# A change to a kernel

A Trainium2 kernel in raw Bass. Each change is traced through the code before it is run; then its result is given, and at the end why.

## The inputs

From the reference program:

~~~python
D_MODEL = 1024
BATCH = 1
SEQ = 256
DEPTH = 2
EPS = 1e-6
ROPE_THETA = 10000.0
D_FF = 2816
CONV_K = 4
BLOCK = 128
D_MIX = 2 * D_MODEL
SSD_WIDTH = D_MIX // 2
SSD_HEAD_DIM = 64
SSD_HEADS = SSD_WIDTH // SSD_HEAD_DIM
SSD_GROUPS = 2
SSD_STATE = 128
SSD_CONV_DIM = SSD_WIDTH + 2 * SSD_GROUPS * SSD_STATE
SSD_CHUNK = 128
ML_WIDTH = D_MIX - SSD_WIDTH
ML_HEADS = 4
ML_V_DIM = ML_WIDTH // ML_HEADS
ML_QK_DIM = ML_V_DIM // 2
ML_CHUNK = 128
HY_SPLITS = (SSD_WIDTH, SSD_CONV_DIM, SSD_HEADS, ML_HEADS * ML_QK_DIM, ML_HEADS * ML_QK_DIM,
             ML_WIDTH, ML_WIDTH, ML_HEADS, ML_HEADS)
HY_IN = sum(HY_SPLITS)
ATT_HEAD_DIM = 64
ATT_HEADS = D_MODEL // ATT_HEAD_DIM
IDX_HEADS = ATT_HEADS // 2
IDX_DIM = ATT_HEAD_DIM
TOPK_MAX = 256
SA_SPLITS = (ATT_HEADS * ATT_HEAD_DIM, ATT_HEAD_DIM, ATT_HEAD_DIM, IDX_HEADS * IDX_DIM, IDX_DIM, IDX_HEADS)
SA_IN = sum(SA_SPLITS)
N_EVEN = (DEPTH + 1) // 2
N_ODD = DEPTH // 2
GRID_W = 64
NA_HEADS = 8
NA_HEAD_DIM = 64
def setup_inputs(seed=0):
    out = dict(first_inputs(seed))
    for name, value in second_inputs(seed + 1).items():
        if name != "x":
            out[name + "_2"] = value
    return out
def setup_inputs(seed=0):
    import zlib
    import numpy as np
    out = dict(_drawn_inputs(seed))
    spreads = {}
    factors = {'hy_conv_b': 2.89,
     'hy_d_skip': 3.611,
     'hy_igate_bias': 64.0,
     'hy_mlstm_norm': 3.438,
     'sa_q_norm': 8.0,
     'sa_k_norm': 8.0,
     'na_q_norm_2': 8.0,
     'na_k_norm_2': 8.0,
     'na_rpb_2': 5.971,
     'gla_gf_up_2': 2.669,
     'gla_gf_bias_2': 22.546,
     'gla_gb_bias_2': 43.04,
     'gla_out_norm_2': 3.886,
     'mla_cq_norm_2': 8.0,
     'mla_ckv_norm_2': 8.0,
     'mla_q_norm_2': 8.0,
     'mla_k_norm_2': 8.0,
     'ffn2_norm_2': 2.696,
     'gla_gb_up_2': 8.0}
    for name, (base, spread) in spreads.items():
        noise = np.random.default_rng([zlib.crc32(name.encode()), seed]).standard_normal(out[name].shape)
        drawn = base * np.exp(spread * noise) if base else spread * noise
        out[name] = __import__('jax').numpy.asarray(drawn.astype(out[name].dtype))
    for name, factor in factors.items():
        out[name] = (out[name] * factor).astype(out[name].dtype)
    return out
~~~

## The kernel

This version passes the check below. Parts that the changes do not touch are left out, as marked.

~~~python
from contextlib import ExitStack
import concourse.bass as bass
import numpy as np
from concourse import mybir
F32 = mybir.dt.float32
F32R = mybir.dt.float32r
BF16 = mybir.dt.bfloat16
I32 = mybir.dt.int32
ALU = mybir.AluOpType
ACT = mybir.ActivationFunctionType
AX = mybir.AxisListType
P = 128
S = 256
TT = S // P
D = 1024
KD = D // P
FF = 2816
DEPTH = 2
EPS = 1e-6
NEG = -1e30
TAKEN_KEY = -3e38
# ... lines 22 to 25 left out
COLS = 256
# ... lines 27 to 34 left out
ML_H = 4
# ... lines 36 to 46 left out
SA_H, SA_IH, SA_D = 16, 8, 64
SA_IN = SA_H * SA_D + 2 * SA_D + SA_IH * SA_D + SA_D + SA_IH
SA_K, SA_V, SA_QI = 1024, 1088, 1152
SA_KI, SA_WI = SA_QI + SA_IH * SA_D, SA_QI + SA_IH * SA_D + SA_D
SA_TILES = (4, 5, 6, 0, 1, 2, 3)
SA_W = [min(COLS, SA_IN - i * COLS) for i in SA_TILES]
SA_ROW = P + S
# ... lines 54 to 59 left out
MLA_H, MLA_NOPE, MLA_R, MLA_DV = 4, 128, 64, 128
# ... lines 61 to 68 left out
G_CW, G_CB, G_SSD, G_ML, G_GLA, G_CQ, G_CKV = 96, 144, 156, 164, 172, 174, 178
# ... lines 70 to 75 left out
C_ID, C_CAUS_T, C_INV = 0, 128, 256
# ... lines 77 to 86 left out
def constants():
# ... lines 88 to 99 left out
    for at, m in ((C_LE, i <= j), (C_GT, i > j), (C_GE, i >= j), (C_LT, i < j)):
        c[:, at:at + P] = same & m
    half = MLA_R // 2
# ... lines 103 to 111 left out
        self.at = {}
    def __call__(self, sem, n=1):
        self.at[sem.name] = self.at.get(sem.name, 0) + n
# ... lines 115 to 117 left out
        self.next, self.uses, self.filled = 0, [0] * 4, [0] * 4
    def take(self, by_piece=False):
        b = self.next
        self.next = (b + 1) % 4
        self.uses[b] += 1
        self.filled[b] += not by_piece
        return b
class Thread:
    def __init__(self, e, step):
        self.e, self.step = e, step
        self.see, self.banks, self.piece = Tally(), Banks(), 0
    def link(self, ins):
        ins.then_inc(self.step, 1)
        self.e.wait_ge(self.step, self.see(self.step))
    def done(self, ins, sem):
        ins.then_inc(sem, 1)
        self.e.wait_ge(sem, self.see(sem))
def two_blocks(nc, A, out):
    with ExitStack() as ctx:
        def sb(name, shape, dt=F32, where=ctx):
            return where.enter_context(nc.sbuf_tensor(name, shape, dt))
        def sem(name):
            return ctx.enter_context(nc.semaphore(name))
        xT = sb("xT", [P, KD, S])
        hT = sb("hT", [P, 2, KD, S], F32R)
# ... lines 143 to 146 left out
        parts = (part_hi, part_lo)
# ... lines 148 to 154 left out
        gated_room = ctx.enter_context(nc.sbuf_tensor("gated_room", [P, 2048], F32))
# ... lines 156 to 165 left out
        squares = sb("squares", [P, 2048])
# ... lines 167 to 173 left out
        stat = sb("stat", [P, 4, 32])
# ... lines 175 to 177 left out
        acc = ctx.enter_context(nc.psum_tensor("acc", [P, 4, 512], F32))
        bank = ctx.enter_context(nc.psum_tensor("bank", [P, 4, 512], F32))
# ... lines 180 to 186 left out
        ctx.enter_context(nc.sbuf_tensor("later_room", [P, TT * SSD_W + ML_H * S], F32))
# ... lines 188 to 219 left out
        with ExitStack() as m:
# ... lines 221 to 224 left out
            with ExitStack() as g:
                sa = sb("sa", [P, TT, SA_IN], where=g)
                sa_kd = sb("sa_kd", [P, TT, 2, P], where=g)
                sa_qT = sb("sa_qT", [P, 8, S], where=g)
                sa_kT = sb("sa_kT", [P, 1, S], where=g)
                sa_qiT = sb("sa_qiT", [P, 4, S], where=g)
                sa_kiT = sb("sa_kiT", [P, 1, S], where=g)
                sa_sc = sb("sa_sc", [P, SA_ROW], where=g)
                sa_m8 = sb("sa_m8", [P, TT, 8], where=g)
                sa_bias = sb("sa_bias", [P, SA_ROW], F32R, where=g)
                sa_ident = sb("sa_ident", [P, P], F32R, where=g)
                sa_index = sb("sa_index", [P, SA_IH, SA_ROW], where=g)
# ... lines 237 to 243 stand in the diff
            z = sb("z", [P, TT, Z_IN], where=m)
            mix = sb("mix", [P, TT, D], where=m)
            gt = sb("gt", [P, TT, D], where=m)
# ... lines 247 to 274 left out
            a_in = squares[:, 1024:2048].rearrange("p (h a n) -> p h a n", h=GLA_H, a=TT)
# ... lines 276 to 282 left out
        x_in = [sem(f"x_in{i}") for i in range(2)]
        sa_score, sa_max, sa_exp, sa_norm = sem("sa_score_full"), sem("sa_max_ready"), sem("sa_exp_ready"), sem("sa_norm_ready")
        sa_flip, sa_flipped, sa_value = sem("sa_flip_full"), sem("sa_flipped"), sem("sa_value_full")
# ... lines 286 to 291 stand in the diff
            sem("na_flip_full"), sem("na_flipped"), sem("na_value_full"), sem("na_out_hi"), sem("na_out_lo"))
        na_src, mla_src, c_squares, c_roots = sem("na_src"), sem("mla_src"), sem("c_squares"), sem("c_roots")
        gl_in, gl_log, gl_decays = sem("gl_in"), sem("gl_log"), sem("gl_decays")
# ... lines 295 to 317 left out
        norm_src, squares_ready = sem("norm_src"), sem("squares_ready")
        flip_src = sem("flip_src")
# ... lines 320 to 324 left out
        ident = const[:, C_ID:C_ID + P]
# ... lines 326 to 344 left out
        def claim(t, by_piece=False):
# ... lines 346 to 370 left out
        def split_hi(t, n, i=None):
            if n < len(PIECES):
                size = PIECES[n]
                t.e.wait_ge(raw_in[n % SLOTS], later(16 * (n // SLOTS + 1), i, 16 * LOOP // SLOTS))
                t.e.activation(part_hi[:, n % SLOTS, 0:size], raw[:, n % SLOTS, 0:size], ACT.Copy).then_inc(hi_ready, 1)
        def split_lo(t, n, i=None):
            if n < len(PIECES):
                size = PIECES[n]
                t.e.wait_ge(hi_ready, later(n + 1, i, LOOP))
                t.e.tensor_tensor(part_lo[:, n % SLOTS, 0:size], raw[:, n % SLOTS, 0:size],
                                  part_hi[:, n % SLOTS, 0:size].bitcast(F32), ALU.subtract).then_inc(lo_ready, 1)
        def next_hi(t):
            t.piece += 1
            split_hi(t, t.piece - 1 + LEAD)
# ... lines 385 to 456 left out
        def down_tile(pe, rows_hl, moving, d, first, last):
            for g, w in PASSES:
                mm = pe.matmul(acc[:, d // 2, (d % 2) * S:(d % 2 + 1) * S], rows_hl(w)[:, d * P:(d + 1) * P], moving(g),
                               start=(first and d % 2 == 0 and g + w == 0), stop=(last and g == 1),
                               skip_group_check=True)
            return mm
        def ffn_down(pe, c, s, first=False, last=False):
# ... lines 464 to 667 left out
        def root_vector(t, total, d, last_factor=False):
            dve = t.e
            o, n = total.offset % 32, total.shape[-1]
            v, y, w = (stat[:, j, o:o + n] for j in (1, 2, 3))
            t.link(dve.tensor_scalar(v, total, 1.0 / d, EPS, ALU.mult, ALU.add))
            t.link(dve.tensor_scalar(y.bitcast(I32), v.bitcast(I32), -0.5, float(0x5f3759df), ALU.mult, ALU.add))
            def weight():
                if n == 1:
                    t.link(dve.scalar_tensor_tensor(w, y, y, v, ALU.mult, ALU.mult))
                else:
                    t.link(dve.tensor_tensor(w, y, y, ALU.mult))
                    t.link(dve.tensor_tensor(w, w, v, ALU.mult))
            weight()
            t.link(dve.scalar_tensor_tensor(total, w, 0.375, w, ALU.mult, ALU.mult))
            t.link(dve.scalar_tensor_tensor(total, w, -1.25, total, ALU.mult, ALU.add))
            t.link(dve.scalar_tensor_tensor(y, total, 1.875, y, ALU.add, ALU.mult))
            weight()
            t.link(dve.tensor_scalar(w, w, -0.5, 1.5, ALU.mult, ALU.add))
            if last_factor:
                return y, w
            t.link(dve.tensor_tensor(y, y, w, ALU.mult))
            return y
# ... lines 690 to 711 left out
        def flip_tensor(t, src, n, rows_out=P, order=None):
            pe, out = t.e, []
            pe.wait_ge(flip_src, t.see(flip_src))
            for k0 in range(0, n, 2):
                b = claim(t)
                out.append((taken[b], t.banks.uses[b]))
                for k in range(k0, min(k0 + 2, n)):
                    for a in range(TT):
                        o = (k - k0) * S + a * P
                        mm = pe.transpose(bank[0:rows_out, b, o:o + P], src(k, a), ident if order is None else order)
                mm.then_inc(full[b], 1)
            return out
# ... lines 724 to 742 left out
        def flip_scalar(t, dst, n, scale=None, rows_out=P):
# ... lines 744 to 754 left out
        def flip_vector(t, dst, n, scale=None, rows_out=P):
# ... lines 756 to 759 left out
        def split_flip_scalar(t, dst, n, scale=None):
# ... lines 761 to 768 left out
        def split_flip_vector(t, dst, n, scale=None, signal=True):
# ... lines 770 to 782 left out
        def project_tensor(t, widths, feature_major=False, h_waits=None, root=False):
            pe = t.e
            for i, w in enumerate(widths):
                s = arrived(t)
                b = claim(t, by_piece=True)
                for a in range(2):
                    def product(k, p, q, first, last):
                        if feature_major:
                            return pe.matmul(bank[:, b, a * S:(a + 1) * S], slot_cols(s, q)[:, k, a * P:(a + 1) * P],
                                             hT[:, p, k, :], start=first, stop=last)
                        return pe.matmul(bank[:, b, a * COLS:a * COLS + w], hT[:, p, k, a * P:(a + 1) * P],
                                         slot_cols(s, q, w)[:, k, :], start=first, stop=last)
                    if h_waits and a == 0:
                        for ks, low in ((range(0, 6), False), (range(0, 4), True), (range(6, KD), False), (range(4, KD), True)):
                            for k in ks:
                                h_waits[low](k)
                                if low:
                                    mm = product(k, 1, 0, False, k == KD - 1)
                                else:
                                    product(k, 0, 0, k == 0, False)
                                    product(k, 0, 1, False, False)
                    else:
                        for k in range(KD):
                            for p, q in PASSES:
                                mm = product(k, p, q, k == 0 and p + q == 0, k == KD - 1 and p == 1)
                    if root and i == 1 and a == 0:
                        root_col_tensor(t)
                mm.then_inc(piece_done, 1)
                if root and i == 1:
                    root_row_tensor(t)
                h_waits = None
# ... lines 814 to 830 left out
        def project_rows_vector(t, dsts, scale=1.0):
# ... lines 832 to 880 left out
        def out_piece(t, actT, k0, first=False, last=False):
# ... lines 882 to 892 left out
            def evicted(b):
                return taken[b], t.banks.uses[b]
# ... lines 895 to 1028 left out
            def values(c, heads):
                for h in heads:
                    b = claim(t)
                    mm = pe.matmul(bank[:, b, 0:ML_VA], ml_decay[:, h // 2, h % 2 * S + c * P:h % 2 * S + (c + 1) * P],
                                   mv[:, c, h, :], start=True, stop=(c == 0))
                    if c:
                        mm = pe.matmul(bank[:, b, 0:ML_VA], qw[:, h, :], cst[:, h, :], start=False, stop=True)
                    mm.then_inc(full[b], 1)
# ... lines 1037 to 1075 left out
        def hybrid_scalar(t):
# ... lines 1077 to 1168 left out
            def values(c, heads):
                for h in heads:
                    b = filled(t)
                    act.activation(hm[:, c, h, :], bank[:, b, 0:ML_VA], ACT.Copy)
                    if c:
                        act.wait_ge(*squared[h])
                    squared.append((taken[b], t.banks.uses[b]))
                    act.activation(junk[:, h, :], bank[:, b, 0:ML_V], ACT.Square,
                                   accum_out=stat[:, 0, 8 + c * ML_H + h:9 + c * ML_H + h]).then_inc(taken[b], 1)
            def squares_of(g):
                act.wait_ge(hy_gated, g + 1)
                for a in range(TT):
                    ins = act.activation(zg[:, a, g * 512:(g + 1) * 512], xs[:, a, g * 512:(g + 1) * 512], ACT.Square,
                                         accum_out=stat[:, 0, 2 * a + g:2 * a + g + 1])
                ins.then_inc(hy_squares, 1)
# ... lines 1184 to 1207 left out
        def hybrid_vector(t):
            dve = t.e
            r = lambda n, k=SSD_H: hrow[0:k, n, :]
            def evicted(b):
                return taken[b], t.banks.uses[b]
# ... lines 1213 to 1232 left out
            first = []
# ... lines 1234 to 1303 left out
            def take():
                b = t.banks.take()
                return evicted(b)
# ... lines 1307 to 1371 left out
            dve.tensor_tensor(kw[:, :, :], bank_of(b).rearrange("p (h n) -> p h n", h=ML_H),
                              cols[:, 0, 56:60].unsqueeze(2).to_broadcast([P, ML_H, P]), ALU.mult).then_inc(taken[b], 1)
# ... lines 1374 to 1398 left out
            dve.sem_inc(hy_roots, 1)
# ... lines 1400 to 1438 left out
        SA_PARTS = ((0, 0, P), (1, P, S))
        def index_tensor(t, h0):
            pe, made = t.e, []
            for h in range(h0, h0 + 4):
                b = claim(t)
                r = 64 * (h % 2)
                for a, o, n in SA_PARTS:
# ... lines 1446 to 1450 left out
        def out_rows_tensor(t, k0):
            pe = t.e
            s = arrived(t)
            for d in range(KD):
                for k in (k0, k0 + 1):
# ... lines 1456 to 1464 stand in the diff
        def out_rows_tail(t):
            pe = t.e
            s = arrived(t)
# ... lines 1468 to 1474 stand in the diff
            mm.then_inc(piece_done, 1)
        def sparse_tensor(t):
            pe = t.e
            all_taken(t)
            project_tensor(t, SA_W[0:4], h_waits=hT_waits(t), root=True)
            index_in = flip_tensor(t, lambda k, a: sa[:, a, SA_QI + k * P:SA_QI + (k + 1) * P], 4)
            index_in += flip_tensor(t, lambda k, a: sa_kd[:, a, 1, :], 1)
            project_tensor(t, SA_W[4:5])
# ... lines 1483 to 1487 left out
            pe.matmul(acc[:, 2, 0:SA_ROW], sa_ident[:, :], sa_bias[:, :], start=True, stop=False, skip_group_check=True)
            pe.wait_ge(sa_diag_made, 1)
            for h in range(SA_IH):
                pe.wait_ge(*made[h])
                for a, o, n in SA_PARTS:
# ... lines 1493 to 1560 stand in the diff
                r = 64 * (h % 2)
                return lambda part: dst[r:r + 64, part, h // 2, :], r, 64
            return at
        def head_views(ap, at, heads, d=64):
            v = ap[:, :, at:at + heads * d].rearrange("p a (h d) -> p a h d", d=d)
            return v
        def index_scalar(t, h0):
            for h in range(h0, h0 + 4):
                b = filled(t)
                t.e.activation(sa_index[:, h, :], bank[:, b, 0:SA_ROW], ACT.Relu,
                               scale=float(SA_IH) ** -0.5 * float(SA_D) ** -0.5).then_inc(taken[b], 1)
        def flip_scaled_scalar(t, dst, n, scale=1.0):
            for k0 in range(0, n, 2):
                m = min(2, n - k0)
                b = filled(t)
                t.e.activation(dst[:, k0:k0 + m, :], bank[:, b, 0:m * S].rearrange("p (k s) -> p k s", s=S), ACT.Copy,
                               scale=scale).then_inc(taken[b], 1)
        def head_root(h):
            return stat[:, 2, 16 * (h // 8):16 * (h // 8) + 16].rearrange("p (a n) -> p n a", a=TT)[:, h % 8, :]
        def sparse_scalar(t):
            act = t.e
            tiles = [sa[:, :, i * COLS:i * COLS + w] for i, w in zip(SA_TILES, SA_W)]
# ... lines 1583 to 1591 left out
            def squares_of(tile, at):
                return act.activation(squares[:, 0:1024].rearrange("p (a n d) -> p a n d", a=TT, d=64)[:, :, at:at + 4, :],
                                      tile.rearrange("p a (n d) -> p a n d", d=64), ACT.Square)
# ... lines 1595 to 1606 left out
            act.activation(squares[:, 1024:1024 + TT * 64].rearrange("p (a d) -> p a d", a=TT), sa[:, :, SA_K:SA_K + 64],
                           ACT.Square).then_inc(squares_ready, 1)
            diagonals(0)
            first = out_of(3)
            flip_scaled_scalar(t, sa_qiT, 4)
            flip_scaled_scalar(t, sa_kiT, 1)
            diagonals(1).then_inc(sa_diag_made, 1)
            act.wait_ge(*first)
            squares_of(tiles[3], 0)
            next_hi(t)
            second = out_of(4)
            act.wait_ge(*second)
            squares_of(tiles[4], 4).then_inc(squares_ready, 1)
# ... lines 1620 to 1663 stand in the diff
            n0 = t.piece
# ... lines 1665 to 1676 stand in the diff
            def joined(v, heads):
                tmp = temps(heads)
                dve.tensor_tensor(v[:, :, :, 0:32], tmp[0], tmp[1], ALU.subtract)
                t.link(dve.tensor_tensor(v[:, :, :, 32:64], tmp[2], tmp[3], ALU.add))
            plain = (cos, sin, sin, cos)
            gained = [sa_rope[:, n, :, :] for n in range(4)]
# ... lines 1683 to 1685 left out
            dve.tensor_scalar(sa_ident[:, :], ident, NEG, None, ALU.mult)
            for a, o, n in SA_PARTS:
# ... lines 1688 to 1700 left out
            dve.sem_inc(flip_src, 2)
            dve.wait_ge(squares_ready, t.see(squares_ready))
            t.link(dve.tensor_reduce(stat[:, 0, 16:18], squares[:, 1024:1024 + TT * 64].rearrange("p (a d) -> p a d", a=TT),
                                     AX.X, ALU.add))
            y = root_vector(t, stat[:, 0, 16:18], 64)
            v = head_views(sa, SA_K, 1)
            k_rows = sa[:, :, SA_K:SA_K + 64]
            t.link(dve.tensor_tensor(k_rows, k_rows, y.unsqueeze(2).to_broadcast([P, TT, 64]), ALU.mult))
            t.link(dve.tensor_tensor(v, v, rows[:, R_SAK:R_SAK + 64].unsqueeze(1).unsqueeze(1)
                                     .to_broadcast([P, TT, 1, 64]), ALU.mult))
            turn(v, 1, plain)
            joined(v, 1)
            for n in range(2):
# ... lines 1714 to 1720 stand in the diff
            next_lo(t)
            next_lo(t)
            for _ in range(3):
                t.banks.take()
            b = t.banks.take(by_piece=True)
            dve.wait_ge(taken[b], t.banks.uses[b])
            turn(first, 8, gained, some=slice(4, 8))
# ... lines 1728 to 1744 stand in the diff
                for a, o, n in SA_PARTS:
                    ins = dve.max(sa_m8[:, a, :], rest[:, o:o + n])
# ... lines 1747 to 1793 stand in the diff
                for i in tiles:
                    load_cols(t, A["w_in_2"][l], i * COLS, min(COLS, Z_IN - i * COLS))
            def load_gates(n):
# ... lines 1797 to 1815 left out
        def evicted(t, b):
            return taken[b], t.banks.uses[b]
# ... lines 1818 to 1869 left out
        def combine(t, n):
# ... lines 1871 to 1880 left out
            dve.sem_inc(acc_taken, 4)
            t.see(acc_taken, 4)
            dve.sem_inc(gt_free, 1)
        def combine_half(t, n):
# ... lines 1885 to 1897 left out
            dve.sem_inc(acc_taken, 2)
            t.see(acc_taken, 2)
        def na_tensor(t, l):
            pe = t.e
            base = NA_H * l
            lo = lambda h: 64 * (h % 2)
# ... lines 1904 to 1923 left out
            for i in range(NA_H + 3):
# ... lines 1925 to 1945 left out
                if h >= 0:
# ... lines 1947 to 1950 left out
                    for st in range(TT):
                        mm = pe.matmul(acc[r:r + 64, 3, 0:S], z[:, st, Z_NV + h * 64:Z_NV + (h + 1) * 64],
                                       soft_pT[:, h % 2, st * S:(st + 1) * S], start=(st == 0), stop=(st == TT - 1),
                                       skip_group_check=True)
# ... lines 1955 to 1959 left out
        def na_scalar(t, l):
# ... lines 1961 to 1982 left out
            def exponential(i):
                act.wait_ge(na_max, base + i + 1)
                for a in range(TT):
                    ins = act.activation(soft[:, i % 3, a, :], soft[:, i % 3, a, :], ACT.Exp,
                                         bias=soft_m[:, i % 2, 0, a:a + 1], accum_out=soft_m[:, i % 2, 1, a:a + 1])
# ... lines 1988 to 2448 left out
        def c_gain(l, k):
            at = (G_CQ if k < 2 else G_CKV) + 2 * l + k % 2
            return gain[:, at:at + 1]
        def triple_vector(t, l):
# ... lines 2453 to 2470 left out
            tables = [gt[:, n, 512:768].rearrange("p (n a c) -> p n a c", n=4, a=TT) for n in range(2)]
            cos = late(C_COS, 64).rearrange("p (a c) -> p a c", a=TT)
            sin = late(C_SIN, 64).rearrange("p (a c) -> p a c", a=TT)
            for at, table in zip((R_MQ, R_MK), tables):
                lo, hi = (rows[:, at + P + n:at + P + n + 32].unsqueeze(1).to_broadcast([P, TT, 32]) for n in (0, 32))
# ... lines 2476 to 2500 left out
            def turn(lo, hi, table, out_lo, out_hi, tmp):
                for n, v in enumerate((lo, hi, lo, hi)):
                    ins = dve.tensor_tensor(tmp[n], v, table(n), ALU.mult)
                t.link(ins)
                dve.tensor_tensor(out_lo, tmp[0], tmp[1], ALU.subtract)
                t.link(dve.tensor_tensor(out_hi, tmp[2], tmp[3], ALU.add))
# ... lines 2507 to 2604 left out
        def _(sp):
# ... lines 2606 to 2619 left out
        at = 0
# ... lines 2621 to 2625 left out
        at = 0
# ... lines 2627 to 2655 left out
        def _(act):
            t = Thread(act, steps["act"])
            act.dma_start(ident, A["constants"][:, 0:P]).then_inc(first_in, 16)
            act.dma_start(*first_gain).then_inc(first_in, 16)
            for half in range(2):
                c = slice(half * 512, (half + 1) * 512)
                act.dma_start(x_tok[:, :, c], A["x"][0].rearrange("(a p) d -> p a d", p=P)[:, :, c]).then_inc(x_in[half], 16)
            b = filled(t)
            act.activation(gain[:, 0:N_GF], bank[:, b, 0:N_GF], ACT.Copy).then_inc(taken[b], 1)
            act.wait_ge(taken[b], t.banks.uses[b])
            for b in range(4):
                act.wait_ge(x_ready, t.see(x_ready))
                for k in (2 * b, 2 * b + 1):
                    act.activation(hT[:, 0, k, :], xT[:, k, :], ACT.Copy, scale=gain[:, k:k + 1]).then_inc(hT_hi, 1)
# ... lines 2670 to 2672 left out
            act.activation(squares[:, :], xT[:, :, :].rearrange("p k s -> p (k s)"), ACT.Square).then_inc(x_squares, 1)
# ... lines 2674 to 2682 left out
            for c in range(4):
                b = filled(t)
                act.activation(x_tok[:, :, c * S:(c + 1) * S], halves(b), ACT.Copy).then_inc(x_token, 1)
        @block.gpsimd
        def _(pool):
# ... lines 2688 to 2699 left out
            def layer_rows(l):
                for at, n, v in ((R_GB, 256, A["gla_gf_bias_2"]), (R_GB + 256, 256, A["gla_gb_bias_2"]),
                                 (R_MQ, 192, A["mla_q_norm_2"]), (R_MK, 192, A["mla_k_norm_2"])):
                    pool.dma_start(rows[:, at:at + n], v[l].partition_broadcast(P)).then_inc(later_in, 16)
                for d, v in enumerate((A["gla_gf_up_2"], A["gla_gb_up_2"])):
                    pool.dma_start(gate_up[:, d, :], v[l]).then_inc(later_in, 16)
            layer_rows(0)
# ... lines 2707 to 2712 stand in the diff
                if l:
                    layer_rows(l)
                rpb = A["na_rpb_2"]
                for a in range(TT):
                    for half in range(2):
                        for r in range(ROWS):
                            row = r - (2 * a + half) + WIN_R - 1
# ... lines 2720 to 2723 left out
                            pool.wait_ge(piece_done, pieces_through(l + 1) + 5 + (2 * a + half) * ROWS + r)
# ... lines 2725 to 2730 left out
                pool.sem_inc(bias_ready, 1)
        @block.vector
        def _(dve):
# ... lines 2734 to 2747 left out
            for k in range(KD):
                if k % 2 == 0:
                    dve.wait_ge(hT_hi, t.see(hT_hi, 2))
                dve.scalar_tensor_tensor(hT[:, 1, k, :], xT[:, k, :], gain[:, k:k + 1], hT[:, 0, k, :].bitcast(F32),
                                         ALU.mult, ALU.subtract).then_inc(hT_ready, 1)
# ... lines 2753 to 2755 left out
            for n in range(4):
# ... lines 2757 to 2763 left out
                if n in (1, 2):
                    dve.sem_inc(bias_room, 1)
# ... lines 2766 to 2770 left out
        def _(pe):
            t = Thread(pe, steps["pe"])
            t.acc_uses = t.roots = 0
            pe.sem_inc(piece_done, SLOTS)
# ... lines 2775 to 2821 left out
~~~

## The check

Each version is built for the chip and then run in the instruction-level simulator with its race detector on. The run must end, and the outputs must be finite and agree with the reference within bounds. A version can fail by a data race, a semaphore race, a deadlock, NaN or inf, wrong values, a read of memory that it has not written, or a refusal by the build. The simulator fills memory that was never written with NaN and refuses most reads of bytes that still belong to an earlier tile.

## Change 1, to the kernel above

~~~diff
--- before.py
+++ after.py
@@ -237,7 +237,7 @@
                 sa_rope = sb("sa_rope", [P, 4, TT, 32], where=g)
                 sa_prob = sb("sa_prob", [P, 3, SA_ROW], where=g)
                 sa_pT = sb("sa_pT", [P, 2, SA_ROW], where=g)
-                sa_m = sb("sa_m", [P, 2, 2, TT], where=g)
+                sa_m = sb("sa_m", [P, 4, 2, TT], where=g)
                 sa_r = sb("sa_r", [P, 2, TT], where=g)
                 sa_rt = sb("sa_rt", [P, 4 * TT * (SA_IH + 1) * 32], where=g)
                 sa_diag = sb("sa_diag", [P, TT, SA_IH, P], where=g)
@@ -286,6 +286,8 @@
         sa_out_hi, sa_out_lo = sem("sa_out_hi"), sem("sa_out_lo")
         sa_mask, sa_diag_made, sa_summed = sem("sa_mask_ready"), sem("sa_diag_made"), sem("sa_index_summed")
         sa_late_full, sa_late_taken = sem("sa_late_query_full"), sem("sa_late_query_taken")
+        sa_late_squares, sa_late_turned = sem("sa_late_squares"), sem("sa_late_query_turned")
+        sa_mean, sa_root = sem("sa_mean_square_ready"), sem("sa_root_ready")
         na_score, na_biased, na_max, na_exp, na_norm = (
             sem("na_score_full"), sem("na_biased"), sem("na_max_ready"), sem("na_exp_ready"), sem("na_norm_ready"))
         na_flip, na_flipped, na_value, na_hi, na_lo = (
@@ -1456,9 +1458,9 @@
                     mm = down_tile(pe, lambda w: slot_rows(s, w)[:, k - k0, :], lambda g: hT[:, g, k, :], d, k == 0,
                                    k == KD - 1)
             mm.then_inc(piece_done, 1)
-        OUT_STEPS = (8, 12, 16)
-        HI_STEPS = (8, 8, 12, 16)
-        LOW_STEPS = (7, 8, 8, 12, 12)
+        OUT_STEPS = (4, 6, 8)
+        HI_STEPS = (4, 4, 6, 8)
+        LOW_STEPS = (3, 4, 4, 6, 6)
         def head_banks(t, to_come=0):
             b = (t.banks.next + to_come - 1) % 4
             return ((b + 1) % 4, (b + 2) % 4), (b + 3) % 4, b
@@ -1468,7 +1470,7 @@
             order = [(d, k) for k in (6, 7) for d in range(4)] + [(d, k) for d in range(4, KD) for k in (6, 7)]
             for d, k in order:
                 if k == 7 and d == 0:
-                    pe.wait_ge(sa_out_lo, SA_H)
+                    pe.wait_ge(sa_out_lo, SA_H // 2)
                 mm = down_tile(pe, lambda w: slot_rows(s, w)[:, k - 6, :], lambda g: hT[:, g, k, :], d, False, k == KD - 1)
                 if k == 7 and d in (1, 3, 5):
                     mm.then_inc(acc_full, 1)
@@ -1493,68 +1495,77 @@
                     mm = pe.matmul(acc[:, 2, o:o + n], sa_diag[:, a, h, :], sa_index[:, h, o:o + n],
                                    start=False, stop=(h == SA_IH - 1), skip_group_check=True)
             mm.then_inc(sa_summed, 1)
-            project_tensor(t, SA_W[5:6])
             heads_in_flips = flip_tensor(t, lambda k, a: sa_kd[:, a, 0, :], 1)
             heads_in_flips += flip_tensor(t, lambda k, a: sa[:, a, k * P:(k + 1) * P], 2)
-            project_tensor(t, SA_W[6:7])
+            project_tensor(t, SA_W[5:6])
             for evicted_at in heads_in_flips:
                 pe.wait_ge(*evicted_at)
-            pe.wait_ge(sa_mask, 1)
-            last_piece = evicted(t, (t.banks.next - 1) % 4)
             lo = lambda h: 64 * (h % 2)
-            score_banks, flip_bank, value_bank = head_banks(t, 1)
-            for i in range(SA_H + 3):
-                if i < SA_H:
-                    if i > 1:
-                        pe.wait_ge(sa_exp, i - 1)
-                    if i == SA_H // 2:
+            def scores(j):
+                for a, o, n in SA_PARTS:
+                    for i in (2 * j, 2 * j + 1):
+                        mm = pe.matmul(score_rows(i)[:, o:o + n], sa_qT[lo(i):lo(i) + 64, j, a * P:(a + 1) * P],
+                                       sa_kT[lo(i):lo(i) + 64, 0, 0:n], start=True, stop=True)
+                mm.then_inc(sa_score, 1)
+            def flips(h):
+                pe.wait_ge(sa_norm, h + 1)
+                if h:
+                    pe.wait_ge(sa_flipped, h)
+                for o in (0, P, 2 * P):
+                    mm = pe.transpose(bank[:, flip_bank, o:o + P], sa_prob[:, h % 3, o:o + P], ident)
+                mm.then_inc(sa_flip, 1)
+            def values(h):
+                pe.wait_ge(sa_flipped, h + 1)
+                if h > 1:
+                    pe.wait_ge(sa_out_lo, h // 2)
+                r = lo(h)
+                pe.matmul(bank[r:r + 64, value_bank, 0:S], sa[:, 0, SA_V:SA_V + SA_D], sa_pT[:, h % 2, 0:S],
+                          start=True, stop=False, skip_group_check=True)
+                pe.matmul(bank[r:r + 64, value_bank, P:S], sa[:, 1, SA_V:SA_V + SA_D], sa_pT[:, h % 2, S:SA_ROW],
+                          start=False, stop=True, skip_group_check=True).then_inc(sa_value, 1)
+            score_banks, flip_bank, value_bank = head_banks(t, 2)
+            score_rows = lambda i: acc[:, 2 + i, :] if i < 2 else bank[:, score_banks[i % 2], :]
+            pe.wait_ge(sa_max, 0 + 1)
+            scores(0)
+            project_tensor(t, SA_W[6:7])
+            last_piece = evicted(t, flip_bank)
+            for j in range(1, SA_H // 2 + 2):
+                if j < SA_H // 2:
+                    if j > 1:
+                        pe.wait_ge(sa_max, 1 + 2 * j)
+                    if j == 2:
+                        pe.wait_ge(*second_flips[0])
+                    if j == SA_H // 4:
                         pe.wait_ge(sa_late_taken, 1)
-                    if i == 4:
-                        pe.wait_ge(*second_flips[0])
-                    b = score_banks[i % 2]
-                    pe.matmul(bank[:, b, 0:SA_ROW], sa_ident[:, :], sa_bias[:, :], start=True, stop=False,
-                              skip_group_check=True)
-                    for a, o, n in SA_PARTS:
-                        mm = pe.matmul(bank[:, b, o:o + n], sa_qT[lo(i):lo(i) + 64, i // 2, a * P:(a + 1) * P],
-                                       sa_kT[lo(i):lo(i) + 64, 0, 0:n], start=False, stop=True, skip_group_check=True)
-                    mm.then_inc(sa_score, 1)
-                if i == 1:
-                    second_flips = flip_tensor(t, lambda k, a: sa[:, a, (k + 2) * P:(k + 3) * P], 2)
-                if i == 2:
-                    pe.wait_ge(*last_piece)
-                if i == SA_H // 2 - 1:
-                    pe.wait_ge(flip_src, t.see(flip_src))
+                    scores(j)
+                if j == SA_H // 4 - 1:
+                    pe.wait_ge(sa_late_turned, 1)
                     for k in range(4):
                         for a in range(TT):
                             o = (k % 2) * S + a * P
                             mm = pe.transpose(acc[:, k // 2, o:o + P], sa[:, a, (k + 4) * P:(k + 5) * P], ident)
                     mm.then_inc(sa_late_full, 1)
-                if i in OUT_STEPS:
-                    if i == OUT_STEPS[0]:
+                if j in OUT_STEPS[0:2]:
+                    if j == OUT_STEPS[0]:
                         acc_is_free(t)
-                    pe.wait_ge(sa_out_lo, i - 4)
-                    out_rows_tensor(t, 2 * OUT_STEPS.index(i))
-                h = i - 2
-                if 0 <= h < SA_H:
-                    pe.wait_ge(sa_norm, h + 1)
-                    if h:
-                        pe.wait_ge(sa_flipped, h)
-                    for n, o in enumerate((0, P, 2 * P)):
-                        mm = pe.transpose(bank[:, flip_bank, o:o + P], sa_prob[:, h % 3, o:o + P], ident)
-                    mm.then_inc(sa_flip, 1)
-                h = i - 3
-                if h >= 0:
-                    pe.wait_ge(sa_flipped, h + 1)
-                    if h == 0:
-                        pe.wait_ge(*second_flips[0])
-                    if h > 1:
-                        pe.wait_ge(sa_out_lo, h - 1)
-                    r = lo(h)
-                    pe.matmul(bank[r:r + 64, value_bank, 0:S], sa[:, 0, SA_V:SA_V + SA_D], sa_pT[:, h % 2, 0:S],
-                              start=True, stop=False, skip_group_check=True)
-                    pe.matmul(bank[r:r + 64, value_bank, P:S], sa[:, 1, SA_V:SA_V + SA_D], sa_pT[:, h % 2, S:SA_ROW],
-                              start=False, stop=True, skip_group_check=True).then_inc(sa_value, 1)
-            pe.wait_ge(sa_out_lo, SA_H - 2)
+                    pe.wait_ge(sa_out_lo, j - 2)
+                    out_rows_tensor(t, 2 * OUT_STEPS.index(j))
+                if j > 1:
+                    values(2 * j - 4)
+                if j == 1:
+                    pe.wait_ge(*last_piece)
+                if j <= SA_H // 2:
+                    flips(2 * j - 2)
+                if j == 1:
+                    second_flips = flip_tensor(t, lambda k, a: sa[:, a, (k + 2) * P:(k + 3) * P], 2)
+                if j > 1:
+                    values(2 * j - 3)
+                if j <= SA_H // 2:
+                    flips(2 * j - 1)
+                if j == OUT_STEPS[2]:
+                    pe.wait_ge(sa_out_lo, j - 2)
+                    out_rows_tensor(t, 2 * OUT_STEPS.index(j))
+            pe.wait_ge(sa_out_lo, SA_H // 2 - 1)
             out_rows_tail(t)
         def pair_of(dst):
             def at(h):
@@ -1620,44 +1631,58 @@
             index_scalar(t, 0)
             index_scalar(t, 4)
             next_hi(t)
-            act.activation(gated_room[:, 0:1], ident[:, 0:1], ACT.Exp)
+            act.activation(gated_room[:, 0:1], ident[:, 0:1], ACT.Ln)
+            def root_of(half):
+                v, w = stat[:, 1, 16 * half:16 * half + 16], stat[:, 3, 16 * half:16 * half + 16]
+                act.wait_ge(sa_mean, half + 1)
+                t.link(act.activation(w, v, ACT.Ln))
+                t.link(act.activation(v, w, ACT.Exp, scale=-0.5))
+                act.activation(stat[:, 2, 16 * half:16 * half + 16], v, ACT.Copy, scale=-1.0).then_inc(sa_root, 1)
+            flip_scaled_scalar(t, sa_kT, 1)
+            flip_scaled_scalar(t, sa_qT[:, 0:2, :], 2, float(SA_D) ** -0.5)
+            root_of(0)
+            next_hi(t)
             third = out_of(5)
             act.wait_ge(*third)
-            act.wait_ge(norm_src, t.see(norm_src))
-            squares_of(tiles[5], 0)
-            flip_scaled_scalar(t, sa_kT, 1)
-            flip_scaled_scalar(t, sa_qT[:, 0:2, :], 2, float(SA_D) ** -0.5)
+            squares_of(tiles[5], 0).then_inc(sa_late_squares, 1)
+            score_banks, flip_bank, value_bank = head_banks(t, 2)
+            def exp_of(i):
+                act.wait_ge(sa_max, 2 + i)
+                for a, o, n in SA_PARTS:
+                    ins = act.activation(sa_prob[:, i % 3, o:o + n], sa_index[:, i % 4, o:o + n], ACT.Exp, scale=-1.0,
+                                         bias=sa_m[:, i % 4, 0, a:a + 1], accum_out=sa_m[:, i % 4, 1, a:a + 1])
+                ins.then_inc(sa_exp, 1)
+            def flipped(h):
+                act.wait_ge(sa_flip, h + 1)
+                act.activation(sa_pT[:, h % 2, :], bank[:, flip_bank, 0:SA_ROW], ACT.Copy).then_inc(sa_flipped, 1)
             next_hi(t)
+            exp_of(0)
             last = out_of(6)
+            exp_of(1)
             act.wait_ge(*last)
-            squares_of(tiles[6], 4).then_inc(squares_ready, 1)
-            t.see(squares_ready, 3)
-            score_banks, flip_bank, value_bank = head_banks(t, 1)
-            for i in range(SA_H + 3):
-                if i < SA_H:
-                    act.wait_ge(sa_max, i + 1)
-                    for a, o, n in SA_PARTS:
-                        ins = act.activation(sa_prob[:, i % 3, o:o + n], bank[:, score_banks[i % 2], o:o + n], ACT.Exp,
-                                             bias=sa_m[:, i % 2, 0, a:a + 1], scale=head_root(i)[:, a:a + 1],
-                                             accum_out=sa_m[:, i % 2, 1, a:a + 1])
-                    ins.then_inc(sa_exp, 1)
-                if i == 1:
+            squares_of(tiles[6], 4).then_inc(sa_late_squares, 1)
+            for j in range(1, SA_H // 2 + 2):
+                if j <= SA_H // 2:
+                    flipped(2 * j - 2)
+                if j == 1:
                     flip_scaled_scalar(t, sa_qT[:, 2:4, :], 2, float(SA_D) ** -0.5)
-                if i == SA_H // 2 - 1:
+                if j == 2:
+                    root_of(1)
+                if j < SA_H // 2:
+                    exp_of(2 * j)
+                if j == SA_H // 4 - 1:
                     act.wait_ge(sa_late_full, 1)
                     act.activation(sa_qT[:, 4:8, :].rearrange("p (b k) s -> p b (k s)", b=2), acc[:, 0:2, :], ACT.Copy,
                                    scale=float(SA_D) ** -0.5).then_inc(sa_late_taken, 1)
-                for _ in range(HI_STEPS.count(i)):
+                if j > 1:
+                    act.wait_ge(sa_value, 2 * j - 2)
+                    act.activation(hT[:, 0, j - 2, :], bank[:, value_bank, 0:S], ACT.Copy).then_inc(sa_out_hi, 1)
+                if j <= SA_H // 2:
+                    flipped(2 * j - 1)
+                if j < SA_H // 2:
+                    exp_of(2 * j + 1)
+                for _ in range(HI_STEPS.count(j)):
                     next_hi(t)
-                h = i - 2
-                if 0 <= h < SA_H:
-                    act.wait_ge(sa_flip, h + 1)
-                    act.activation(sa_pT[:, h % 2, :], bank[:, flip_bank, 0:SA_ROW], ACT.Copy).then_inc(sa_flipped, 1)
-                h = i - 3
-                if h >= 0:
-                    act.wait_ge(sa_value, h + 1)
-                    r = 64 * (h % 2)
-                    act.activation(hT[r:r + 64, 0, h // 2, :], bank[r:r + 64, value_bank, 0:S], ACT.Copy).then_inc(sa_out_hi, 1)
         def sparse_vector(t):
             dve = t.e
             cos, sin = rope1[:, 0, :, :], rope1[:, 1, :, :]
@@ -1665,12 +1690,12 @@
             def temps(heads):
                 return [sa_rt[:, n * TT * heads * 32:(n + 1) * TT * heads * 32]
                         .rearrange("p (a h c) -> p a h c", a=TT, h=heads) for n in range(4)]
-            def turn(v, heads, tables, parts=(0, 1, 2, 3), some=None):
+            def turn(v, heads, tables, some=None):
                 some = some or slice(0, heads)
                 n_some = some.stop - some.start
                 tmp = [x[:, :, some, :] for x in temps(heads)]
                 lo, hi = v[:, :, some, 0:32], v[:, :, some, 32:64]
-                for n in parts:
+                for n in range(4):
                     ins = dve.tensor_tensor(tmp[n], (lo, hi)[n % 2], tables[n].unsqueeze(2).to_broadcast([P, TT, n_some, 32]),
                                             ALU.mult)
                 t.link(ins)
@@ -1714,7 +1739,7 @@
                 ins = dve.tensor_copy(sa_kd[:, :, 0, n * 64:(n + 1) * 64], k_rows)
             t.link(ins)
             dve.sem_inc(flip_src, 1)
-            first, second = head_views(sa, 0, 8), head_views(sa, 512, 8)
+            first = head_views(sa, 0, 8)
             b = t.banks.take(by_piece=True)
             dve.wait_ge(taken[b], t.banks.uses[b])
             turn(first, 8, gained, some=slice(0, 4))
@@ -1728,17 +1753,21 @@
             dve.wait_ge(squares_ready, t.see(squares_ready))
             joined(first, 8)
             dve.sem_inc(flip_src, 2)
+            def mean_of(half):
+                dve.tensor_scalar(stat[:, 1, 16 * half:16 * half + 16], stat[:, 0, 16 * half:16 * half + 16], 1.0 / SA_D, EPS,
+                                  ALU.mult, ALU.add).then_inc(sa_mean, 1)
             t.link(dve.tensor_reduce(stat[:, 0, 0:16], squares[:, 0:1024].rearrange("p (n d) -> p n d", n=16), AX.X, ALU.add))
             dve.sem_inc(norm_src, 1)
-            root_vector(t, stat[:, 0, 0:16], 64)
+            mean_of(0)
             for _ in range(4 + 4):
                 t.banks.take()
-            t.banks.take(by_piece=True)
             for _ in range(2):
                 t.banks.take()
             t.banks.take(by_piece=True)
+            score_banks, flip_bank, value_bank = head_banks(t, 2)
+            score_rows = lambda i: acc[:, 2 + i, :] if i < 2 else bank[:, score_banks[i % 2], :]
+            t.banks.take(by_piece=True)
             t.banks.take()
-            score_banks, flip_bank, value_bank = head_banks(t)
             dve.wait_ge(sa_summed, 1)
             for turn_n in range(TOPK // 8):
                 rest = acc[:, 2, :] if turn_n == 0 else sa_sc
@@ -1747,47 +1776,57 @@
                 t.link(ins)
                 for a, o, n in SA_PARTS:
                     ins = dve.match_replace(sa_sc[:, o:o + n], sa_m8[:, a, :], rest[:, o:o + n], TAKEN_KEY)
+                if turn_n:
+                    t.link(ins)
+                else:
+                    t.done(ins, sa_max)
+            for a, o, n in SA_PARTS:
+                ins = dve.scalar_tensor_tensor(sa_sc[:, o:o + n], sa_sc[:, o:o + n], 0.5 * TAKEN_KEY,
+                                               sa_bias[:, o:o + n].bitcast(F32), ALU.is_gt, ALU.max)
+            t.link(ins)
+            t.link(dve.tensor_scalar(sa_sc[:, :], sa_sc[:, :], NEG, None, ALU.mult))
+            dve.wait_ge(sa_root, 1)
+            def masked(i):
+                dve.wait_ge(sa_score, i // 2 + 1)
+                for a, o, n in SA_PARTS:
+                    ins = dve.tensor_tensor_reduce(sa_index[:, i % 4, o:o + n], score_rows(i)[:, o:o + n], sa_sc[:, o:o + n],
+                                                   head_root(i)[:, a:a + 1], -NEG, ALU.add, ALU.min, sa_m[:, i % 4, 0, a:a + 1])
+                ins.then_inc(sa_max, 1)
+            def normed(h):
+                dve.wait_ge(sa_exp, h + 1)
+                t.link(dve.reciprocal(sa_r[:, h % 2, :], sa_m[:, h % 4, 1, :]))
+                for a, o, n in SA_PARTS:
+                    ins = dve.tensor_scalar(sa_prob[:, h % 3, o:o + n], sa_prob[:, h % 3, o:o + n],
+                                            sa_r[:, h % 2, a:a + 1], None, ALU.mult)
+                ins.then_inc(sa_norm, 1)
+            def late_sums(at):
+                dve.wait_ge(sa_late_squares, at // 4 + 1)
+                ins = dve.tensor_reduce(stat[:, 0, 16:32].rearrange("p (a n) -> p a n", a=TT)[:, :, at:at + 4],
+                                        squares[:, 0:1024].rearrange("p (a n d) -> p a n d", a=TT, d=64)[:, :, at:at + 4, :],
+                                        AX.X, ALU.add)
                 t.link(ins)
-            for a, o, n in SA_PARTS:
-                ins = dve.scalar_tensor_tensor(sa_bias[:, o:o + n], sa_sc[:, o:o + n], 0.5 * TAKEN_KEY,
-                                               sa_bias[:, o:o + n].bitcast(F32), ALU.is_gt, ALU.max)
-            ins.then_inc(sa_mask, 1)
-            for i in range(SA_H + 3):
-                if i < SA_H:
-                    dve.wait_ge(sa_score, i + 1)
-                    for a, o, n in SA_PARTS:
-                        ins = dve.tensor_reduce(sa_m[:, i % 2, 0, a:a + 1], bank[:, score_banks[i % 2], o:o + n], AX.X,
-                                                ALU.max, negate=True)
-                    t.link(ins)
-                    dve.tensor_tensor(sa_m[:, i % 2, 0, :], sa_m[:, i % 2, 0, :], head_root(i), ALU.mult).then_inc(sa_max, 1)
-                h = i - 1
-                if 0 <= h < SA_H:
-                    dve.wait_ge(sa_exp, h + 1)
-                    t.link(dve.reciprocal(sa_r[:, h % 2, :], sa_m[:, h % 2, 1, :]))
-                    for a, o, n in SA_PARTS:
-                        ins = dve.tensor_scalar(sa_prob[:, h % 3, o:o + n], sa_prob[:, h % 3, o:o + n],
-                                                sa_r[:, h % 2, a:a + 1], None, ALU.mult)
-                    ins.then_inc(sa_norm, 1)
-                if i == 2:
-                    dve.wait_ge(squares_ready, t.see(squares_ready))
-                    t.link(dve.tensor_reduce(stat[:, 0, 16:32], squares[:, 0:1024].rearrange("p (n d) -> p n d", n=16), AX.X,
-                                             ALU.add))
-                if i == 3:
-                    root_vector(t, stat[:, 0, 16:32], 64)
-                if i in (4, 5):
-                    turn(second, 8, gained, ((0, 1), (2, 3))[i - 4])
-                if i == 6:
-                    joined(second, 8)
-                    dve.sem_inc(flip_src, 1)
+            for j in range(SA_H // 2 + 2):
+                if j == SA_H // 4:
+                    dve.wait_ge(sa_root, 2)
+                if j < SA_H // 2:
+                    masked(2 * j)
+                if 1 <= j <= SA_H // 2:
+                    normed(2 * j - 1)
+                if j < SA_H // 2:
+                    masked(2 * j + 1)
+                if j < 2:
+                    late_sums(4 * j)
+                if j == 1:
+                    mean_of(1)
+                if j > 1:
+                    dve.wait_ge(sa_out_hi, j - 1)
+                    dve.tensor_tensor(hT[:, 1, j - 2, :], bank[:, value_bank, 0:S], hT[:, 0, j - 2, :].bitcast(F32),
+                                      ALU.subtract).then_inc(sa_out_lo, 1)
+                if j < SA_H // 2:
+                    normed(2 * j)
                 for n, step in enumerate(LOW_STEPS):
-                    if step == i:
+                    if step == j:
                         split_lo(t, n0 + 7 + n)
-                h = i - 3
-                if h >= 0:
-                    dve.wait_ge(sa_out_hi, h + 1)
-                    r = 64 * (h % 2)
-                    dve.tensor_tensor(hT[r:r + 64, 1, h // 2, :], bank[r:r + 64, value_bank, 0:S],
-                                      hT[r:r + 64, 0, h // 2, :].bitcast(F32), ALU.subtract).then_inc(sa_out_lo, 1)
             t.piece = n0 + 9
         def triple_sync(t, l):
             def load_z(tiles):
@@ -2707,6 +2746,16 @@
             pool.wait_ge(later_in, later_loaded(0))
             def pieces_through(n):
                 return SLOTS + sum(len(FFN_PIECES) + len(m) for m in MIXER_PIECES[:n + 1]) + n * len(FFN_PIECES)
+            second = head_views(sa, 512, 8)
+            halves_of = (second[:, :, :, 0:32], second[:, :, :, 32:64])
+            turned = [sa_rt[:, n * 512:(n + 1) * 512].rearrange("p (a h c) -> p a h c", a=TT, h=8) for n in range(4)]
+            pool.wait_ge(sa_late_squares, 2)
+            for n in range(4):
+                ins = pool.tensor_tensor(turned[n], halves_of[n % 2],
+                                         sa_rope[:, n, :, :].unsqueeze(2).to_broadcast([P, TT, 8, 32]), ALU.mult)
+            t.link(ins)
+            pool.tensor_tensor(halves_of[0], turned[0], turned[1], ALU.subtract)
+            t.done(pool.tensor_tensor(halves_of[1], turned[2], turned[3], ALU.add), sa_late_turned)
             win = late(C_WIN, GRID_W)
             for l in range(DEPTH):
                 pool.wait_ge(bias_room, l + 1)
~~~

### Trace

1. Hunks in order.
 - `sa_m` grows to 4 slots.
 - Four semaphores are added: `sa_late_squares`, `sa_late_turned`, `sa_mean`, `sa_root`.
 - The step tuples and the tail wait are halved.
 - PE: heads run in pairs. The flips move before piece 5, the first scores go to `acc` 2 and 3, and the first pair precedes piece 6.
 - ACT: roots come from Ln/Exp, exponentials read `sa_index`, and whole 128-row value copies are made. The `norm_src` wait and the `squares_ready` tally go.
 - DVE: the mask becomes an additive `sa_sc`, and `tensor_tensor_reduce` writes `sa_index[:, i % 4]`. The second rotary moves to Pool.

2. Arithmetic of the mask. `sa_sc` becomes a 0/1 flag times NEG. Masked entries are (score - 1e30) times a negative root, hence about +1e30·r. The reduction takes `ALU.min` from 1e30, which gives minus the row maximum. ACT then computes exp(-x + min), so masked entries give 0. With r at most 1000 nothing overflows. The signs agree with `scale=-1.0` in `root_of`.

3. `sa_max` counts. The first top-k turn makes it 1, and `masked(i)` makes it 2+i. `exp_of(i)` waits for 2+i. `scores(2)` waits for 5, which is after `masked(3)`, the last reader of the same two banks. `scores(7)` waits for 15, after `masked(13)`. `scores(0)` waits for 1, after the turn-0 reads of `acc[:, 2, :]`. This holds for reuse inside the loop; `scores(1)` has no `sa_max` wait and is taken in step 7.

4. Are the `sa_index` and `sa_prob` slots safe? `masked(4)` at j=2 follows `normed(0)`, which waited for `sa_exp` 1, so the old slot has been read. `exp_of(3)` at j=1 reuses `sa_prob` slot 0 after `flipped(0)` saw `sa_flip` 1. At j=7, `exp_of(15)` follows `flipped(12)`. `sa_m` slot 0 is rewritten at i=4, after `normed(0)` waited its own exponentials and linked the reciprocal. These close.

5. Value bank. `values(2)` and `values(3)` wait for `sa_out_lo` 1. ACT at j=2 waits for `sa_value` 2 and copies both halves; DVE then waits for `sa_out_hi` 1. At j=9 ACT waits for 16. The output steps at j=4, 6, 8 wait for 2, 4, 6, matching k rows 0-1, 2-3, 4-5. The tail waits for 7 and then 8. DVE produces 2 at j=3, so there is no cycle there.

6. Late half. ACT increments `sa_late_squares` to 1 and 2. DVE sums each, then `mean_of(1)` makes `sa_mean` 2 and ACT's `root_of(1)` at j=2 makes `sa_root` 2, needed by DVE at j=4. Pool waits for 2, so tiles 5 and 6 have been evicted and squared. `sa_rt` was last used by `joined(first, 8)`, linked before `mean_of(0)`, which ACT waited on before those squares. PE waits for `sa_late_turned` at j=3. Pool touches only SBUF. The removed `norm_src` wait as protection of `squares` is replaced by `sa_mean` 1, which comes after the linked reduction. Its tally is another matter: `dve.sem_inc(norm_src, 1)` remains while ACT no longer sees it. Later users are left out, so nothing is concluded.

7. Bank assignment around the last pieces. Let N be `t.banks.next` when `head_banks(t, 2)` is called. The uses just before it are: kd flip in N-3, q flip in N-2, piece 5 in N-1. `b = N+1`; the score banks are N+2 and N+3, flip is N, value is N+1. Modulo 4, score bank 0 is N-2 (q flip), score bank 1 is N-1 (piece 5), flip is piece 6's bank, and value is the kd bank.

8. Who frees each before PE writes it? The q and kd flips are covered by `for evicted_at in heads_in_flips`. The flip bank is covered by `last_piece`, the value bank by the claim in `second_flips`. Score bank 1 still holds piece 5. `scores(1)` runs first in j=1 and writes `score_rows(3)`, that bank, with no wait in front: `if j > 1` skips `sa_max`.

9. Does something earlier order it? `project_tensor(t, SA_W[6:7])` claims bank N, whose previous user is the last index product at N-4, not piece 5. `sa_max` 1 comes from DVE's first top-k turn, which depends on `sa_summed`. `arrived` for piece 6 depends on its hi and lo splits. ACT's `next_hi` works `LEAD` ahead, and one `next_hi` stands before `third = out_of(5)`. With any positive lead, piece 6's split precedes that eviction. The bodies of `arrived`, `claim` and `out_of` are left out, but their visible uses give no path from piece 5's eviction to `scores(1)`.

10. In the earlier order, piece 5 came before the two flips. Its bank was then the value bank, claimed again by `second_flips`, and both score banks were flip banks with waits. Moving the project after the flips exchanged those roles without a wait on piece 5. ACT's `act.wait_ge(*third)` orders ACT only. The Trainium skill's PSUM page says a TensorE write and another engine's read of one bank and quadrant must be semaphore-guarded.

11. Deadlock on first trips? ACT's `exp_of(0)` precedes `out_of(6)`; it needs `masked(0)`, `scores(0)` and `root_of(0)`, none of which needs piece 6 evicted. DVE's `late_sums(0)` needs only piece 5. No cycle appears.

12. The unguarded rewrite of piece 5's bank exists on every schedule as a missing order, even if ACT usually finishes during piece 6's matmuls. It ranks above the unseen `norm_src` tally. The forecast is a data race on `bank[:, score_banks[1], :]` between ACT's eviction and PE's `scores(1)`.

Verdict before the run: it fails with a data race (chance of passing: 24 in 100).

### Result

The version produced NaN or inf.

~~~text
NonfiniteError: dt.float32@const_set:[[288, 128], [1, 1]]_acted has 127 nonfinite elements, 99.21875%
~~~

## Trying a fix

The message names an ACT result on [[288, 128], [1, 1]]: one column of 128 partitions, 127 of them nonfinite. The changed `act.activation(gated_room[:, 0:1], ident[:, 0:1], ACT.Ln)` reads the identity's first column, one 1 and 127 zeros. Ln(1) is 0 and Ln(0) is minus infinity, hence 127 of 128, or 99.21875%. `ACT.Exp` was finite there. As written, without a bias, the throwaway activation needs a function finite at 0; Exp also belongs to the set holding Ln and Exp.

Two slips are mended as well. Step 8's piece 5 bank gets a wait before `scores(1)`. ACT's tallies dropped one `norm_src` and, of the old three `squares_ready`, the two still issued; later waits likely rest on them.

~~~diff
--- before.py
+++ after.py
@@ -1526,4 +1526,5 @@
             score_banks, flip_bank, value_bank = head_banks(t, 2)
             score_rows = lambda i: acc[:, 2 + i, :] if i < 2 else bank[:, score_banks[i % 2], :]
+            fifth_piece = evicted(t, score_banks[1])
             pe.wait_ge(sa_max, 0 + 1)
             scores(0)
@@ -1534,4 +1535,6 @@
                     if j > 1:
                         pe.wait_ge(sa_max, 1 + 2 * j)
+                    else:
+                        pe.wait_ge(*fifth_piece)
                     if j == 2:
                         pe.wait_ge(*second_flips[0])
@@ -1632,5 +1635,5 @@
             index_scalar(t, 4)
             next_hi(t)
-            act.activation(gated_room[:, 0:1], ident[:, 0:1], ACT.Ln)
+            act.activation(gated_room[:, 0:1], ident[:, 0:1], ACT.Exp)
             def root_of(half):
                 v, w = stat[:, 1, 16 * half:16 * half + 16], stat[:, 3, 16 * half:16 * half + 16]
@@ -1662,4 +1665,6 @@
             act.wait_ge(*last)
             squares_of(tiles[6], 4).then_inc(sa_late_squares, 1)
+            t.see(norm_src)
+            t.see(squares_ready, 2)
             for j in range(1, SA_H // 2 + 2):
                 if j <= SA_H // 2:
~~~

Exp of 0 and 1 is finite, so the reported value goes. The new PE wait counts piece 5's eviction, which ACT reaches after `root_of(0)` without needing any score, so it closes no cycle. The tallies match the increments that remain, one and two, and cannot exceed them. The main risk is a second fault hidden until now: the first nonfinite value stopped the run before the paired heads, the Pool rotary and `tensor_tensor_reduce` were exercised. Chance of passing: 66 in 100.

The patched version deadlocked.

~~~text
DeadlockException: Deadlock detected!
simulate(): machine quiescent with 53 timeline(s) still parked — deadlock:
  core 0 I-15253: parked on DeviceAcquire { device: Engine { engine: PE, component: WAIT_STAGE }, role: OTHER, parts: DeviceParts { mask: 65535, mode: 0 } }
  core 0 I-15253: parked on SemWait { wait: SyncWait { sync_type: semaphore, id: 113, ant_name: Some("bank_taken2"), wait_mode: sem_ge_imm, wait_value: Some(24), wait_reg: None }, receive_overhead_ns: 29 }
  core 0 I-15254: parked on DeviceAcquire { device: Engine { engine: PE, component: WAIT_STAGE }, role: OTHER, parts: DeviceParts { mask: 65535, mode: 0 } }
  core 0 I-15255: parked on DeviceAcquire { device: Engine { engine: PE, component: WAIT_STAGE }, role: OTHER, parts: DeviceParts { mask: 65535, mode: 0 } }
[cut]
~~~

### A second try, on top of the first

The first fault is gone: no nonfinite value is reported, and a deadlock that it hid now shows. PE is parked on `bank_taken2`, which has not reached 24; the rest is cut, so which claim or wait this is stays likely only.

Counting `next_hi(t)` in the printed part of `sparse_scalar`: before the change three calls plus four in `HI_STEPS`; after it, four plus four. The call added after `root_of(0)` was not taken from elsewhere. Each call advances `t.piece`, so ACT now splits one piece further ahead. ACT then likely waits for a piece that PE has yet to finish, while PE needs a bank that ACT has yet to evict. `LOW_STEPS` keeps five splits. The added call must go; the older one after piece 5 stays.

~~~diff
--- before.py
+++ after.py
@@ -1645,5 +1645,4 @@
             flip_scaled_scalar(t, sa_qT[:, 0:2, :], 2, float(SA_D) ** -0.5)
             root_of(0)
-            next_hi(t)
             third = out_of(5)
             act.wait_ge(*third)
~~~

ACT again makes seven printed calls, as in the passing kernel, and its piece count leaves the sparse part unchanged. At j = 4, 6 and 8 the `HI_STEPS` calls come with the output pieces PE consumes, as steps 8, 12 and 16 did. No wait is dropped. The cut message leaves the blocked engine unproven, and the two tallies or a left-out count could still be behind the stall; a later fault may also show. Chance of passing: 57 in 100.

The patched version passed the check.

With the other hunks in place, removing the added `next_hi(t)` was the sole edit between the deadlock and the pass, so that surplus call is confirmed; the patched version was not run on a chip. The message names PE's wait, `bank_taken2` at 24, but not its line; what ACT waited on is inferred, since the rest was cut. The first try's "so it closes no cycle" left out the `next_hi(t)` that then stood between `root_of(0)` and `third = out_of(5)`. No run tells the count of the calls from the place of the added one. The piece 5 wait and both tallies were never tested alone. The patch ends both failures. Going back to Exp likely only quiets the check, and whether that line loads the set that Ln needs is not shown. Restoring ACT's `norm_src` wait could replace that tally.

## Why change 1 failed

ScalarE computes func(scale · in + bias), so under this check even a throwaway activation must be finite on every input it reads; the old function was, on zeros and ones alike. The value is likely never used, so on that reading only the checker objects to it. The Trainium skill's page "ScalarE: Activation LUTs" prices a table switch at about 2.7 µs, which is likely all that such a line is for.

The second fault has its own rule: an added call that advances an engine's piece counter makes that engine ask for a later piece at each following call, until a call is dropped to make up for it, and the waits that the engine counts from that counter must allow that. Before the change the count of calls kept ACT in step.

The trace in hindsight. Step 1 reduced the line to "roots come from Ln/Exp", and no step visited the warm-up. The change was treated as covering only `root_of`, whose input is a mean square plus `EPS`. Step 2 checked overflow but never the domain of the new logarithm. ACT reaches the warm-up before `root_of(0)`, so the run stopped there, and step 12's forecast of a data race named the wrong failure.

The bank roles of step 7 recount correctly: score bank 1 is N-1, piece 5's bank, and `scores(1)` has no wait for it. The patched version adds that wait, but no run reported the race, so it stays a finding from the code.

Step 9 speaks of one `next_hi` before `third = out_of(5)`, but after the index products two are printed there, and step 1 does not list the added one. Step 11 looked for a cycle among the semaphores of the first trips and did not count these calls; the deadlock came from the surplus. The `norm_src` tally that step 6 left open is realigned in the patched version, without a run that shows the need.

To carry over. When a change swaps the function of an activation, a warm-up included, put the actual input values through the new function on every partition: a logarithm over an identity column meets zeros. In this check an activation's result that nothing uses must still be finite. When calls that advance a counter are moved or added, count them before and after.
